# Two token-mixing blocks and a product-key expert layer over 256 tokens

A Trainium2 kernel in Tile, and a series of changes to it. Each change is traced through the code, then its result is given.

Each weight chunk that goes through `weights` is loaded on the sync queue, split into a high part by ScalarE and a low part by VectorE, and used in three TensorE matmuls that accumulate in PSUM. `lin` runs one projection, hands its PSUM result to a consumer, and calls `beside` so that steps of another generator are issued among its matmuls. `block2` interleaves `chain`, which holds the `rwkv` steps and the `mlstm` heads, with the projections listed in `BESIDE`, and `merge` multiplies the projections of the two mixer outputs by the gates `gr` and `gf`. Most large tiles of the two blocks come from `_Slots`, which hands out and takes back tags by size class, and semaphores derived from the traced order of reads and writes order the engines. `experts` fills `W` with activations times gates and then accumulates it against the value weights in `acc`, on top of the residual.

## The inputs

The reference program's inputs, by name, type and shape:

~~~text
x: float32 [1, 256, 1024]
c: float32 [1, 1024]
ctx: float32 [1, 256, 1024]
c_ctx: float32 [1024]
w_mod: float32 [1, 1024, 6144]
b_mod: float32 [1, 6144]
norm1_w: float32 [1, 1024]
w_in: float32 [1, 1024, 3584]
ret_decay_f: float32 [1, 8]
ret_decay_b: float32 [1, 8]
w_ret_out: float32 [1, 1024, 1024]
w_four_out: float32 [1, 512, 1024]
w_branch_gate: float32 [1, 1024, 2048]
b_branch_gate: float32 [1, 2048]
w_out: float32 [1, 1024, 1024]
norm2_w: float32 [1, 1024]
w_up: float32 [1, 1024, 5632]
conv_w: float32 [1, 3, 5632]
conv_b: float32 [1, 5632]
w_down: float32 [1, 2816, 1024]
final_norm_w: float32 [1024]
norm1_g_2: float32 [1, 1024]
w_in_2: float32 [1, 1024, 5896]
rw_mu_2: float32 [1, 1792]
rw_w0_2: float32 [1, 512]
rw_w_up_2: float32 [1, 64, 512]
rw_a0_2: float32 [1, 512]
rw_a_up_2: float32 [1, 64, 512]
rw_g_up_2: float32 [1, 128, 512]
rw_k_k_2: float32 [1, 512]
rw_k_a_2: float32 [1, 512]
rw_r_k_2: float32 [1, 8, 64]
rw_gn_w_2: float32 [1, 512]
rw_gn_b_2: float32 [1, 512]
ml_conv_q_w_2: float32 [1, 4, 512]
ml_conv_q_b_2: float32 [1, 512]
ml_conv_k_w_2: float32 [1, 4, 512]
ml_conv_k_b_2: float32 [1, 512]
ml_b_i_2: float32 [1, 4]
ml_b_f_2: float32 [1, 4]
ml_norm_w_2: float32 [1, 512]
gate_b_2: float32 [1, 2048]
p_rw_2: float32 [1, 512, 1024]
p_ml_2: float32 [1, 512, 1024]
w_out_2: float32 [1, 1024, 1024]
norm2_g_2: float32 [1, 1024]
peer_w_q_2: float32 [1, 1024, 2048]
peer_sub_keys_2: float32 [1, 8, 2, 128, 128]
peer_u_2: float32 [1, 16384, 1024]
peer_v_2: float32 [1, 16384, 1024]
final_g_2: float32 [1024]
~~~

## The kernel

This version passes the check below. Parts that the changes do not touch are left out, as marked.

~~~python
import math
from contextlib import ExitStack
import numpy as np
import concourse.bass as bass
import concourse.tile as tile
from concourse import mybir
from concourse._compat import with_exitstack
F32 = mybir.dt.float32
F32R = mybir.dt.float32r
BF16 = mybir.dt.bfloat16
U32 = mybir.dt.uint32
AF = mybir.ActivationFunctionType
ALU = mybir.AluOpType
AX = mybir.AxisListType
PSUM = bass.MemoryType.PSUM
P = 128
T = 256
D = 1024
KT = D // P
NB = T // P
RH = 8
FFN = 2816
NUP = 11
TOPK = 16
PH = 8
START = "ssssmqmfmqmxnlnnn" + "f" + "hssss" + "c" + "qfqfqf"
HEADS = (27, 29, 31, 32)
NUPS = (11, 11, 11, 11)
BESIDE = (("v", 1), ("o", 1), ("q", 1), ("k", 1), ("g0", 2), ("g1", 2), ("g2", 1), ("g3", 1))
EPS = 1e-6
def _blob(parts):
    cols, off, arrs = {}, 0, []
    for name, a in parts:
        a = np.asarray(a, np.float32)
        full = np.zeros((P, int(np.prod(a.shape[1:]))), np.float32)
        full[: a.shape[0]] = a.reshape(a.shape[0], -1)
        cols[name] = (off, a.shape)
        off += full.shape[1]
        arrs.append(full)
    return np.ascontiguousarray(np.concatenate(arrs, axis=1)), cols
def _consts1():
# ... lines 42 to 50 left out
    for m in range(P):
        if m % 64 < 32:
            rot[m + 32, m] = -1.0
        else:
            rot[m - 32, m] = 1.0
    al = 2 * np.pi * np.outer(t, t) / T
# ... lines 57 to 60 left out
    _DFT = np.ascontiguousarray(np.concatenate([dl[:P], dl[P:], dd], axis=1).astype(np.float32))
    c = np.arange(384)[None, :] - 128 - p[:, None]
    return [
        ("rot", rot), ("cos", cos), ("sin", sin),
        ("toepa", np.maximum(c, 0)), ("toepb", np.maximum(-c, 0)),
        ("ip1", np.tile(t + 1, (P, 1))), ("rev", np.tile(T - t, (P, 1))),
    ]
def _consts2():
# ... lines 69 to 89 left out
    return [
# ... lines 91 to 95 left out
        ("reset", np.tile((t % 64 != 0), (P, 1))),
        ("causal", p[:, None] <= p[None, :]),
    ]
def _cols(v):
    return np.asarray(v).reshape(-1, P).T
# ... lines 101 to 125 left out
def _chunks(w, width=512):
    k, n = w.shape
    return np.ascontiguousarray(w.reshape(k // P, P, n // width, width).transpose(2, 1, 0, 3))
def _layout(i):
# ... lines 130 to 133 left out
    io = np.ascontiguousarray(np.stack([np.eye(P), np.ones((P, P)), np.ones((P, P)), np.tile(np.arange(P), (P, 1))], axis=1).astype(np.float32))
# ... lines 135 to 158 left out
    return a, (v1c, k1c), v2c
def pulls(work, n):
    def f():
        for _ in range(n):
            next(work, None)
    return f
class _Slots:
    def __init__(self, pool, classes):
        self.pool = pool
        self.classes = sorted(classes)
        self.free_ = {c: [f"s{c}_{i}" for i in range(n)] for c, n in classes}
        self.at = {}
    def __call__(self, shape, name, dt=F32):
        n = int(np.prod(shape[1:])) * 4
        c = next(c for c, _ in self.classes if c >= n)
        tag = self.free_[c].pop(0)
        t = self.pool.tile(shape, dt, tag=tag, name=name)
        self.at[name] = (c, tag)
        return t
    def free(self, *names):
        for n in names:
            c, tag = self.at.pop(n)
            self.free_[c].append(tag)
class _Builder:
    def __init__(self, tc, a, v1c, v2c, out, dbg):
        self.tc, self.nc, self.a, self.out, self.dbg = tc, tc.nc, a, out, dbg
        self.v1c, self.v2c = v1c, v2c
        self.busy = False
        self.ahead = []
    def dump(self, name, ap):
        if self.dbg is not None and name in self.dbg:
            self.nc.sync.dma_start(self.dbg[name], ap)
    def ps(self, name, dt=F32):
        return self.pp.tile([P, 512], dt, tag="b", name=name, bufs=4)
    def psd(self, name):
        return self.pp.tile([P, 512], F32, tag="d", name=name, bufs=4)
    def tmp(self, shape, name, dt=F32):
        n = int(np.prod(shape[1:]))
        tag, bufs = next(x[1:] for x in ((64, "t0", 8), (256, "t1", 6), (512, "t2", 4)) if x[0] >= n)
        return self.tp.tile(shape, dt, tag=tag, name=name, bufs=bufs)
    def split(self, src, h, l):
        self.nc.scalar.copy(h, src)
        self.nc.vector.tensor_sub(l, src, h.bitcast(F32))
    def weights(self, src, n=512, kts=2):
        nc = self.nc
        w = kts * n
        v = lambda t: t[:, :w].rearrange("p (k n) -> p k n", k=kts)
        wf = v(self.wp.tile([P, 1024], F32, tag="wf", name="wf", bufs=4))
        wh = v(self.wp.tile([P, 1024], F32R, tag="wh", name="wh", bufs=3))
        wl = v(self.wp.tile([P, 1024], F32R, tag="wl", name="wl", bufs=3))
        nc.sync.dma_start(wf, src)
        self.split(wf, wh, wl)
        return wh, wl
    def mm_b(self, ps, w, xs, k0, kts, c0, start, stop, n=P):
        nc, (xh, xl), (wh, wl) = self.nc, xs, w
        for k in range(kts):
            s, e = start and k == 0, stop and k == kts - 1
            p, q = wh[:, k, c0:c0 + n], wl[:, k, c0:c0 + n]
            nc.tensor.matmul(ps, p, xh[:, k0 + k, :], start=s, stop=False, skip_group_check=True)
            nc.tensor.matmul(ps, p, xl[:, k0 + k, :], start=False, stop=False, skip_group_check=True)
            nc.tensor.matmul(ps, q, xh[:, k0 + k, :], start=False, stop=e, skip_group_check=True)
    def mm_a(self, ps, w, xs, k0, kts, b, n, start, stop):
        nc, (xh, xl), (wh, wl) = self.nc, xs, w
        for k in range(kts):
            s, e = start and k == 0, stop and k == kts - 1
            x, y = xh[:, k0 + k, b * P:(b + 1) * P], xl[:, k0 + k, b * P:(b + 1) * P]
            nc.tensor.matmul(ps, x, wh[:, k, :n], start=s, stop=False)
            nc.tensor.matmul(ps, x, wl[:, k, :n], start=False, stop=False)
            nc.tensor.matmul(ps, y, wh[:, k, :n], start=False, stop=e)
    def lin(self, src, kts, n, bs=(), as_=(), beside=None):
        for _ in self.lin_units(src, kts, n, bs, as_, beside):
            pass
    def lin_units(self, src, kts, n, bs=(), as_=(), beside=None):
        pb = [[self.psd("psb").rearrange("p (a t) -> p a t", a=2) for _ in range(n // 256)] for _ in bs]
        pa = [[self.psd("psa") for _ in range(NB)] for _ in as_]
# ... lines 234 to 266 left out
    def rstd(self, xt, w=None, eps=None, sums=None):
        nc = self.nc
        if sums is None:
            sums = self.squares(xt, w, warm=w is not None)
        for _ in sums:
            pass
        ps = self.pss
        r = self.tmp([P, T], "rstd")
        nc.scalar.activation(r, ps[:, :T], AF.Sqrt, bias=self.eps if eps is None else eps, scale=1.0 / D)
        nc.vector.reciprocal(r, r)
        return r
# ... lines 278 to 289 left out
    def normed(self, xt, r, mul, add):
        h, l = (self.hp.tile([P, KT, T], F32R, tag=i, name="hx" + i) for i in "hl")
        return (h, l), self.norming(xt, r, mul, add, h, l)
    def blob(self, src, cols, name, tag, width, queue=None):
        t = self.cp.tile([P, width], F32, tag=tag, name=name)
        (queue or self.nc.sync).dma_start(t[:, :src.shape[1]], src)
        def get(n):
            o, shp = cols[n]
            w = int(np.prod(shp[1:]))
            ap = t[:shp[0], o:o + w]
            if len(shp) == 3:
                ap = ap.rearrange("p (a b) -> p a b", a=shp[1])
            return ap
        return get
    def rope(self, dst, scale):
        nc = self.nc
        def consume(ps, n0):
            s = self.tmp([P, 2, T], "rs")
            nc.scalar.activation(s, ps, AF.Copy, scale=scale)
            pr = self.ps("psr").rearrange("p (a t) -> p a t", a=2)
            for i in range(2):
# ... lines 311 to 317 left out
    def block1(self, xt):
        nc, tc, a, S = self.nc, self.tc, self.a, self.S
        V = self.V1
        xct = S([P, KT, T], "xct")
        ident, ones = self.ident, self.ones
        cp = self.cp
        cs = cp.tile([P, KT, 2], F32, name="cs")
        nc.scalar.activation(cs, V("cv"), AF.Silu)
        mod = cp.tile([P, 48], F32, name="mod")
        modc = cp.tile([P, 16], F32, name="modc")
        def mod_load(j, k0):
            wf = self.wp.tile([P, 1024], F32, tag="wf", name="wf", bufs=4).rearrange("p (k n) -> p k n", k=2)
            nc.sync.dma_start(wf, a["wmod"][j][:, k0:k0 + 2])
            return wf
        csh = cp.tile([P, KT, 2], F32R, name="csh")
        csl = cp.tile([P, KT, 2], F32R, name="csl")
        self.split(cs, csh, csl)
        def mod_first(j):
            ps = self.ps("psm")
            for k0 in range(0, KT, 2):
                wh, wl = self.weights(a["wmod"][j][:, k0:k0 + 2])
                for k in range(2):
                    x, y = csh[:, k0 + k], csl[:, k0 + k]
                    nc.tensor.matmul(ps[:2], x, wh[:, k], start=k0 + k == 0, stop=False)
                    nc.tensor.matmul(ps[:2], x, wl[:, k], start=False, stop=False)
                    nc.tensor.matmul(ps[:2], y, wh[:, k], start=False, stop=k0 + k == KT - 1)
                if k0 + 2 < KT:
                    yield
            row = self.tmp([2, 512], "mrow")
            nc.scalar.copy(row, ps[:2])
            pt = self.ps("pst").rearrange("p (n c) -> p n c", c=2)
            for n in range(4):
                nc.tensor.transpose(pt[:, n, :], row[:, n * P:(n + 1) * P], ident[:2, :2])
            b = V("bmod")[:, 4 * j:4 * j + 4]
            nc.vector.tensor_add(mod[:, 4 * j:4 * j + 4], pt[:, :4, 0], b)
            nc.vector.tensor_add(modc[:, 4 * j:4 * j + 4], pt[:, :4, 1], b)
            yield
        def mod_rest():
            accs = [S([P, 512], "macc%d" % i) for i in range(2)]
            wf = mod_load(4, 0)
            for j in range(4, 12):
                acc = accs[j % 2]
                for k0 in range(0, KT, 2):
                    w = wf
                    if k0 + 2 < KT:
                        wf = mod_load(j, k0 + 2)
                    elif j < 11:
                        wf = mod_load(j + 1, 0)
                    for k in range(2):
                        if k0 + k == 0:
                            nc.vector.tensor_scalar(acc, w[:, k], cs[:, 0, 0:1], None, op0=ALU.mult)
                        else:
                            nc.vector.scalar_tensor_tensor(acc, w[:, k], cs[:, k0 + k, 0:1], acc, op0=ALU.mult, op1=ALU.add)
                    yield
                pt = self.ps("pst")
                for n in range(4):
                    nc.tensor.matmul(pt[:, n:n + 1], acc[:, n * P:(n + 1) * P], ones[:, 0:1], start=True, stop=True)
                nc.vector.tensor_add(mod[:, 4 * j:4 * j + 4], pt[:, :4], V("bmod")[:, 4 * j:4 * j + 4])
            S.free("macc0", "macc1")
            yield
        rest = mod_rest()
        m1 = cp.tile([P, 2, KT], F32, name="m1")
        def scales(j):
            js = slice(4 * j, 4 * j + 4)
            for i, m in enumerate((mod, modc)):
                nc.vector.scalar_tensor_tensor(m1[:, i, js], m[:, 8 + 4 * j:12 + 4 * j], 1.0, V("n1w")[:, js], op0=ALU.add, op1=ALU.mult)
        first = mod_first(0)
        next(first)
        self.consts()
        lgp = cp.tile([P, 2, 4], F32, name="lgp")
        lgr = cp.tile([P, 2, 8], F32, name="lgr")
        for i, (p, d) in enumerate((("dfp", "dfr"), ("dbp", "dbr"))):
            nc.scalar.activation(lgp[:, i], V(p), AF.Exp)
            nc.scalar.activation(lgr[:, i], V(d), AF.Exp)
        nc.vector.tensor_scalar(lgp, lgp, -1.0, None, op0=ALU.mult)
        nc.vector.tensor_scalar(lgr, lgr, -1.0, None, op0=ALU.mult)
        wl = V("wl")
        wctx = cp.tile([P, 2, 2, 8], F32, name="wctx")
# ... lines 396 to 399 left out
        self.fc = fc = cp.tile([P, KT], F32, name="fc")
        nc.vector.tensor_mul(fc, V("fnw"), V("fnw"))
        nc.scalar.activation(fc, fc, AF.Sqrt, bias=self.eps)
        pulls(first, 3)()
        nc.sync.dma_start(xt, a["xt"])
        r = self.rstd(xt)
        first = mod_first(2)
        pulls(first, 4)()
        scales(0)
        hc = tuple(S([P, KT, T], "hc" + i, F32R) for i in "hl")
        hx, soon = self.normed(xt, r, m1[:, 0], mod[:, 0:8])
        qt = S([P, 4, T], "qt")
        f = S([P, 2, 512], "f")
        def fcopy(ps, b):
            nc.scalar.copy(f[:, b], ps)
        gq = self.lin_units(a["win"][0], KT, 512, bs=[(hx, self.rope(qt, 0.125))])
        gf = self.lin_units(a["win"][6], KT, 512, as_=[(hx, fcopy)])
        second = mod_first(1), mod_first(3)
        work = {"s": soon, "m": second[0], "n": second[1], "q": gq, "f": gf}
        for i in START:
            if i == "x":
                nc.sync.dma_start(xct, a["ct"])
            elif i == "c":
                self.busy = True
# ... lines 424 to 427 left out
            elif i == "l":
                self.C1 = C = self.blob(a["con1"], self.v1c[1], "con1", "blob", self.wid)
            else:
                next(work[i], None)
        late = self.norming(xct, rc, m1[:, 1], modc[:, 0:8], *hc)
        kt = S([P, 4, T], "kt")
        kw = S([P, 2, 2, 512], "kw")
        def kctx(ps, b):
            ps = ps.rearrange("p (h d) -> p h d", h=8)
            for i in range(2):
                nc.vector.tensor_mul(kw[:, i, b].rearrange("p (h d) -> p h d", h=8), ps,
                                     wctx[:, i, b, :, None].to_broadcast([P, 8, 64]))
        units = iter(range(1000))
        def beside():
            n = next(units)
            if n < 12 or n % 2 == 0:
                next(rest, None)
# ... lines 445 to 449 left out
            def copy_to(dst, j=j):
                def f(ps, b):
                    nc.scalar.copy(dst[:, b, j * 512:(j + 1) * 512], ps)
                return f
# ... lines 454 to 468 left out
        stat = cp.tile([P, 2, RH, 2], F32, name="stat")
# ... lines 470 to 502 left out
            def silu(ps, b, j=j):
                nc.scalar.activation(gs[:, b, j * 512:(j + 1) * 512], ps, AF.Silu)
# ... lines 505 to 508 left out
            def gates(ps, n0, j=j):
                for i in range(2):
                    n = 4 * j + n0 + i
                    nc.scalar.activation((gr if n < 8 else gf)[:, n % 8], ps[:, i], AF.Sigmoid, bias=V("bbg")[:, n:n + 1])
# ... lines 513 to 534 left out
        rs = cp.tile([P, 2, RH], F32, name="rs8")
# ... lines 536 to 543 left out
        roh, rol = (self.hp.tile([P, KT, T], F32R, tag=i, name="ro" + i) for i in "hl")
# ... lines 545 to 554 left out
        def half():
            yield beside()
            yield beside()
            for _ in range(2):
                for _ in range(2):
                    next(sums)
                yield beside()
        half = pulls(half(), 1)
        for j in range(2):
            def yout(ps, n0, j=j):
                for i in range(2):
                    n = 4 * j + n0 + i
                    nc.vector.scalar_tensor_tensor(xt[:, n], ps[:, i], mod[:, 16 + n:17 + n], xt[:, n], op0=ALU.mult, op1=ALU.add)
# ... lines 568 to 572 left out
        m2 = cp.tile([P, KT], F32, name="m2")
# ... lines 574 to 578 left out
        def down(j, fh, fl):
            for k in range(2):
                w = self.weights(a["wdn"][j][:, k:k + 1], D, 1)
                for n in range(8):
                    self.mm_b(acc[n // 2][:, n % 2], w, (fh[:, k:k + 1], fl[:, k:k + 1]), 0, 1, n * P,
                              j == 0 and k == 0 and n % 2 == 0, j == NUP - 1 and k == 1)
            S.free("fh%d" % j, "fl%d" % j)
# ... lines 586 to 610 left out
        self.dump("x2", xt)
    def merge(self, beside, gr, gf, one, two):
        nc, S = self.nc, self.S
        for j in range(2):
            def first(ps, n0, j=j):
                n = 4 * j + n0
                nc.vector.tensor_mul(gf[:, n:n + 2], ps, gf[:, n:n + 2])
            self.lin(two[0][j], two[1], 512, bs=[(two[2], first)], beside=beside)
        x = one[2]() if callable(one[2]) else one[2]
        mh = S([P, KT, T], "mh", F32R)
        ml = S([P, KT, T], "ml", F32R)
        for j in range(2):
            def second(ps, n0, j=j):
                n = 4 * j + n0
                nc.vector.tensor_mul(gr[:, n:n + 2], ps, gr[:, n:n + 2])
                nc.vector.tensor_add(gr[:, n:n + 2], gr[:, n:n + 2], gf[:, n:n + 2])
                self.split(gr[:, n:n + 2], mh[:, n:n + 2], ml[:, n:n + 2])
            self.lin(one[0][j], one[1], 512, bs=[(x, second)], beside=beside)
        return mh, ml
    def block2(self, xt, C, V):
        nc, tc, a, S = self.nc, self.tc, self.a, self.S
        gp, f = self.cp, self.V1("fnw")
        fn = gp.tile([P, KT], F32, name="fn")
        nc.vector.tensor_mul(fn, f, V("n1g"))
        hx, soon = self.normed(xt, self.rstd(xt, self.fc, self.eps2), fn, None)
        r = self.rstd(xt)
        pre = {}
        def early():
            for n in ("mq", "mk", "og"):
                pre[n] = S([P, 4, T], n)
            for n in ("gr", "gf"):
                pre[n] = S([P, KT, T], n)
        self.early, self.pre, self.yr = early, pre, None
        chain = self.chain(hx, soon, xt, r, C, V)
        next(chain)
        va = self.va = self.cp.tile([P, 2, 4, P + 1], F32, name="va")
        nc.vector.memset(va[:, :, :, P:], 1.0)
        gr, gf = pre["gr"], pre["gf"]
        def vcopy(ps, b):
            nc.scalar.copy(va[:, b, :, :P], ps.rearrange("p (h d) -> p h d", h=4))
        def osig(ps, n0):
            nc.scalar.activation(pre["og"][:, n0:n0 + 2], ps, AF.Sigmoid)
        def gates(j):
            def f(ps, n0):
                for i in range(2):
                    n = 4 * j + n0 + i
                    nc.scalar.activation((gr if n < 8 else gf)[:, n % 8], ps[:, i], AF.Sigmoid, bias=V("gb")[:, n:n + 1])
            return f
        lins = {
            "q": (a["wml"][0], [(hx, self.ml_conv(pre["mq"], "cqw", "cqb", None, V))], []),
            "k": (a["wml"][1], [(hx, self.ml_conv(pre["mk"], "ckw", "ckb", P ** -0.5, V))], []),
            "v": (a["wml"][2], [], [(hx, vcopy)]),
            "o": (a["wml"][3], [(hx, osig)], []),
        }
        for j in range(4):
            lins["g%d" % j] = (a["wg2"][j], [(hx, gates(j))], [])
        for n, m in BESIDE:
            w, bs, as_ = lins[n]
            self.lin(w, KT, 512, bs=bs, as_=as_, beside=pulls(chain, m))
        while self.yr is None:
            next(chain)
        def last():
            for _ in chain:
                pass
            return self.ym
        mh, ml = self.merge(pulls(chain, 1), gf, gr, (a["pml"], 4, last), (a["prw"], 4, self.yr))
        S.free("yrh", "yrl", "ymh", "yml", "gr", "gf")
        sums = self.squares(xt, last=3, warm=True)
        half = iter([None] * 2 + [sums] * 2)
        def squares():
            s = next(half)
            if s is not None:
                next(s)
                next(s)
        for j in range(2):
            def yout(ps, n0, j=j):
                n = 4 * j + n0
                nc.vector.tensor_add(xt[:, n:n + 2], ps, xt[:, n:n + 2])
            self.lin(a["wo2"][j], KT, 512, bs=[((mh, ml), yout)], beside=squares if j else None)
        self.sums = sums
        S.free("mh", "ml")
        self.dump("x4", xt)
    def chain(self, hx, soon, xt, r, C, V):
        heads = self.mlstm(C, V)
        for i, _ in enumerate(self.rwkv(hx, soon, xt, r, C, V)):
            yield
            if i in HEADS:
                next(heads)
        yield from heads
        yield from self.mlstm_end(V)
    def rwkv(self, hx, soon, xt, r, C, V):
        nc, tc, a, S = self.nc, self.tc, self.a, self.S
        ident, rp = self.ident, self.cp
        omu = rp.tile([P, 14], F32, name="omu")
        nc.vector.tensor_scalar(omu, V("mu"), -1.0, 1.0, op0=ALU.mult, op1=ALU.add)
        def shift(dst, m0):
            def consume(ps, n0):
                for i in range(2):
                    d, m = dst[:, n0 + i], m0 + n0 + i
                    nc.scalar.activation(d, ps[:, i], AF.Copy, scale=omu[:, m:m + 1])
                    nc.vector.scalar_tensor_tensor(d[:, 1:], ps[:, i, :T - 1], V("mu")[:, m:m + 1], d[:, 1:], op0=ALU.mult, op1=ALU.add)
            return consume
        zl = self.tmp([P, 2, T], "zl")
        self.lin(a["wlo"][0], KT, 256, bs=[(hx, shift(zl, 12))], beside=pulls(soon, 4))
        self.early()
        zk = S([P, 4, T], "zk")
        self.lin(a["wrw"][1], KT, 512, bs=[(hx, shift(zk, 4))])
        for k in range(KT):
            nc.vector.scalar_tensor_tensor(xt[:, k], xt[:, k], self.V1("fnw")[:, k:k + 1], r, op0=ALU.mult, op1=ALU.mult)
# ... lines 720 to 722 left out
        z = {}
        first = self.rwkv_first(zl, zk, z, C, V)
        self.lin(a["wrw"][0], KT, 512, bs=[(hx, shift(zr, 0))], beside=pulls(first, 1))
        self.lin(a["wrw"][2], KT, 512, bs=[(hx, shift(zv, 8))], beside=pulls(first, 1))
        for _ in first:
            pass
        lw, at, gt, kk, nr = (z[n] for n in ("lw", "at", "gt", "kk", "nr"))
        self.ml_gates(hx, C, V)
        yield
        kr = S([P, 4, 2, 2, P], "kr")
        bt = S([P, 4, T], "bt")
        bon = S([P, 4, T], "bon")
        oka = rp.tile([P, 4], F32, name="oka")
        nc.vector.tensor_scalar(oka, V("ka"), -1.0, 1.0, op0=ALU.mult, op1=ALU.add)
        pend = rp.tile([P, 4, 4], F32, name="pend")
        sp = lambda x: x.rearrange("p (b t) -> p b t", b=2)
        for n in range(4):
# ... lines 740 to 743 left out
            nc.vector.tensor_sub(pm, cl, lw[:, n])
            nc.scalar.activation(pm, pm, AF.Exp, scale=-c)
            pd = self.tmp([P, T], "pd")
            nc.scalar.activation(pd, cl, AF.Exp, scale=-c)
            nc.scalar.activation(cl, cl, AF.Exp, scale=c)
            nc.vector.tensor_copy(pend[:, n], pd.rearrange("p (c t) -> p c t", c=4)[:, :, 63])
# ... lines 750 to 767 left out
        zs = [self.cp.tile([P, 4, 64], F32, name="zs%d" % i) for i in range(4)]
# ... lines 769 to 795 left out
            def turn():
                for g in range(2):
                    ps = self.ps("pstt").rearrange("p (a t) -> p a t", a=4)
                    for y in range(4):
                        nc.tensor.transpose(ps[:, y], rt[:, 4 * g + y], ident)
                    nc.scalar.copy(tt[:, 4 * g:4 * g + 4], ps)
# ... lines 802 to 900 left out
    def rwkv_first(self, zl, zk, z, C, V):
        nc, a, S = self.nc, self.a, self.S
        lora = self.wp.tile([P, 1024], F32, tag="wf", name="lora", bufs=4)
# ... lines 904 to 930 left out
        nr = self.cp.tile([8, T], F32, name="nr")
# ... lines 932 to 936 left out
    def ml_gates(self, hx, C, V):
        nc, a = self.nc, self.a
        ident, mp = self.ident, self.cp
        ps = self.ps("psi")
        self.mm_b(ps[:8, :T], self.weights(a["wif"][0], 8, KT), hx, 0, KT, 0, True, True, 8)
        zi = self.tmp([8, T], "zi")
        nc.scalar.copy(zi, ps[:8, :T])
        pf = self.ps("psfg")
        nc.tensor.matmul(pf[:4, :T], C("fsel"), zi, start=True, stop=True)
        fg = self.tmp([4, T], "fgate")
        nc.vector.tensor_scalar(fg, pf[:4, :T], V("bf"), None, op0=ALU.add)
        ea = self.tmp([4, T], "ea")
        nc.scalar.activation(ea, fg, AF.Abs)
        nc.scalar.activation(ea, ea, AF.Exp, scale=-1.0)
        nc.scalar.activation(ea, ea, AF.Ln, bias=1.0)
        nc.vector.scalar_tensor_tensor(fg, fg, 0.0, ea, op0=ALU.min, op1=ALU.subtract)
        bc = self.tmp([4, T], "bc")
        nc.vector.tensor_tensor_scan(bc, self.onesrow[:4], fg, 0.0, op0=ALU.mult, op1=ALU.add)
        gr = self.tmp([4, T], "grr")
        nc.vector.scalar_tensor_tensor(gr, zi[:4], V("bi"), bc, op0=ALU.add, op1=ALU.subtract)
        rho = mp.tile([4, T], F32, name="rho")
# ... lines 958 to 960 left out
        gc = mp.tile([P, 2, 2, 4], F32, name="gc")
        ps = self.ps("psgc").rearrange("p (a c) -> p a c", c=4)
        for i, s in enumerate((gr, mm)):
            for b in range(2):
                nc.tensor.transpose(ps[:, 2 * i + b, :], s[:, b * P:(b + 1) * P], ident[:4, :4])
        nc.vector.tensor_copy(gc.rearrange("p a b c -> p (a b) c"), ps[:, :4])
        nc.scalar.activation(gc[:, 1], gc[:, 1], AF.Exp, scale=-1.0)
        self.rho, self.gc = rho, gc
    def ml_conv(self, dst, w, bias, scale, V):
        nc = self.nc
        def consume(ps, n0):
            for i in range(2):
                n = n0 + i
                d = dst[:, n]
                nc.scalar.activation(d, ps[:, i], AF.Identity, bias=V(bias)[:, n:n + 1], scale=V(w)[:, 3, n:n + 1])
                for j in range(3):
                    o = 3 - j
                    nc.vector.scalar_tensor_tensor(d[:, o:], ps[:, i, :T - o], V(w)[:, j, n:n + 1], d[:, o:], op0=ALU.mult, op1=ALU.add)
            d = dst[:, n0:n0 + 2]
            nc.scalar.activation(d, d, AF.Silu)
            if scale is not None:
                nc.vector.tensor_scalar(d, d, scale, None, op0=ALU.mult)
        return consume
    def mlstm(self, C, V):
        nc, tc, a, S = self.nc, self.tc, self.a, self.S
        ident, mp = self.ident, self.cp
        qt, kt, og, va, rho, gc = self.pre["mq"], self.pre["mk"], self.pre["og"], self.va, self.rho, self.gc
        num = self.num = S([P, 2, 4, P], "num")
        den = self.den = mp.tile([P, 2, 4], F32, name="den")
        stat = self.mstat = mp.tile([P, 2, 4, 2], F32, name="mstat")
        for h in range(4):
            pr = self.ps("psrho")
            nc.tensor.matmul(pr[:, :T], C("sel4")[:, h], rho, start=True, stop=True)
            pts = []
            for s in range(2):
                t0 = s * P
                n = T - t0
                e = self.tmp([P, T], "me")
                nc.vector.tensor_scalar(e[:, :n], pr[:, t0:T], gc[:, 0, s, h:h + 1], 0.0, op0=ALU.subtract, op1=ALU.max)
                nc.scalar.activation(e[:, :n], e[:, :n], AF.Exp, scale=-1.0)
                nc.vector.tensor_mul(e[:, :P], e[:, :P], C("causal"))
                ps = self.ps("psms")
                nc.tensor.matmul(ps[:, :n], kt[:, h, t0:t0 + P], qt[:, h, t0:], start=True, stop=True)
                pt = self.tmp([P, T], "mpt")
                nc.vector.tensor_mul(pt[:, :n], ps[:, :n], e[:, :n])
                pts.append(pt)
            for b in range(2):
                po = self.ps("psmo")
                for s in range(b + 1):
                    nc.tensor.matmul(po[:, :P + 1], pts[s][:, (b - s) * P:(b - s) * P + P], va[:, s, h, :], start=s == 0, stop=s == b)
                nc.scalar.activation(den[:, b, h:h + 1], po[:, P:P + 1], AF.Abs)
                bs = self.tmp([P, 6], "mbs")
                nc.vector.bn_stats(bs, po[:, :P])
                nc.vector.bn_aggr(stat[:, b, h], bs)
                nc.scalar.copy(num[:, b, h], po[:, :P])
            yield
        S.free("mq", "mk")
    def mlstm_end(self, V):
        nc, S, ident, mp = self.nc, self.S, self.ident, self.cp
        num, den, stat, og, gc = self.num, self.den, self.mstat, self.pre["og"], self.gc
        ymh = S([P, 4, T], "ymh", F32R)
        yml = S([P, 4, T], "yml", F32R)
        vr = mp.tile([P, 2, 4], F32, name="vr")
        for h in (1, 3):
            hs = slice(h - 1, h + 1)
            d, r = den[:, :, hs], vr[:, :, hs]
            nc.vector.tensor_max(d, d, gc[:, 1, :, hs])
            nc.vector.reciprocal(d, d)
            nc.vector.tensor_mul(r, stat[:, :, hs, 1], d)
            nc.vector.tensor_mul(r, r, d)
            nc.scalar.activation(r, r, AF.Sqrt, bias=self.eps_ml)
            nc.vector.reciprocal(r, r)
            nc.vector.tensor_mul(r, r, d)
            for g in (h - 1, h):
                for b in range(2):
                    nc.vector.tensor_scalar(num[:, b, g], num[:, b, g], stat[:, b, g, 0:1], vr[:, b, g:g + 1], op0=ALU.subtract, op1=ALU.mult)
                ps = self.ps("pstm2")
                for b in range(2):
                    nc.tensor.transpose(ps[:, b * P:(b + 1) * P], num[:, b, g], ident)
                nc.vector.scalar_tensor_tensor(og[:, g], ps[:, :T], V("mnw")[:, g:g + 1], og[:, g], op0=ALU.mult, op1=ALU.mult)
                self.split(og[:, g], ymh[:, g], yml[:, g])
            yield
        S.free("num")
        self.dump("yml", og)
        S.free("og")
        self.ym = ymh, yml
    def residual(self, xt):
        nc = self.nc
        self.acc = [[self.ps("acc") for _ in range(2)] for _ in range(NB)]
        for b in range(NB):
            for k in range(KT):
                nc.tensor.matmul(self.acc[b][k // 4][:, k % 4 * P:(k % 4 + 1) * P], xt[:, k, b * P:(b + 1) * P], self.ident,
                                 start=k % 4 == 0, stop=False, skip_group_check=True)
    def k2(self, shape, name, dt=F32):
        return self.kp.tile(shape, dt, tag="k", name=name, bufs=6)
    def ksm(self, shape, name, dt=F32):
        return self.kp.tile(shape, dt, tag="m", name=name, bufs=8)
# ... lines 1058 to 1060 left out
        def best(v, i, x):
            nc.vector.max(v[:, 0:8], x)
            nc.vector.max_index(i[:, 0:8], v[:, 0:8], x)
            nc.vector.match_replace(x, v[:, 0:8], x, neg)
            nc.vector.max(v[:, 8:16], x)
            nc.vector.max_index(i[:, 8:16], v[:, 8:16], x)
# ... lines 1067 to 1104 left out
    def experts(self, th, tl):
        nc, a, kp = self.nc, self.a, self.kp
        ident, iota = self.ident, self.iota
        W = self.bp.tile([P, P, T], F32, name="W")
        self.pick = [kp.tile([P, 3, PH, TOPK], F32, tag="pick", name="pick%d" % b, bufs=3) for b in range(NB)]
# ... lines 1110 to 1112 left out
        late = []
        def settle(keep=0):
            while len(late) > keep:
                late.pop(0)()
        def put(ps):
            n, t0 = self.n, 4 * self.m
            if t0 < T:
                nc.scalar.activation(W[:, n:n + 2, t0:], ps[:, :, t0:], AF.Gelu)
            if t0:
                g = self.k2([P, 2, T], "g")[:, :, :t0]
                nc.scalar.activation(g, ps[:, :, :t0], AF.Gelu)
                nc.vector.tensor_mul(W[:, n:n + 2, :t0], W[:, n:n + 2, :t0], g)
            self.n += 2
        def up(between=None):
            n = self.un
            self.un += 1
            w = self.weights(a["put"][n], P, KT)
            if between is not None:
                between()
            settle()
            if n % 2 == 0:
                self.ups = self.psd("psu").rearrange("p (a t) -> p a t", a=2)
            ps = self.ups
            self.mm_b(ps[:, n % 2], w, (th, tl), 0, KT, 0, n % 2 == 0, True)
            if n % 2:
                late.append(lambda: put(ps))
        def onehot(m):
            p = pt[4 * m // P]
            ts = slice(4 * m % P, 4 * m % P + 4)
            q1 = self.k2([P, 4, P], "q1")
            q2 = self.k2([P, 4, P], "q2")
            for i in range(4):
                t = 4 * m % P + i
                nc.vector.tensor_scalar(q1[:, i], iota, p[:, 0, t:t + 1], p[:, 2, t:t + 1], op0=ALU.is_equal, op1=ALU.mult)
            nc.vector.tensor_tensor(q2, iota[:, None, :].to_broadcast([P, 4, P]), p[:, 1, ts, None].to_broadcast([P, 4, P]), op=ALU.is_equal)
            return q1, q2
        def gates(q1, q2):
            ps = self.psd("psg").rearrange("p (a t) -> p a t", a=4)
            for i in range(4):
                nc.tensor.matmul(ps[:, i], q2[:, i], q1[:, i], start=True, stop=True)
            def put():
                n, t0 = self.n, 4 * self.m
                v = W[:, :, t0:t0 + 4].rearrange("p i t -> p t i")
                if n:
                    nc.vector.tensor_mul(v[:, :, :n], ps[:, :, :n], v[:, :, :n])
                if n < P:
                    nc.scalar.copy(v[:, :, n:], ps[:, :, n:])
                self.m += 1
            return put
        todo = []
        def beside():
            while todo:
                if next(todo[0], 0) is None:
                    return
                todo.pop(0)
        for j in range(4):
            def cq(ps, n0):
                nc.scalar.copy(q[n0 // 2], ps)
            q = [self.k2([P, 2, T], "pq") for _ in range(2)]
            self.lin(a["wq"][j], KT, 512, bs=[((th, tl), cq)], beside=beside)
            while todo:
                beside()
            up()
            sk = self.wp.tile([P, 1024], F32, tag="wf", name="sk", bufs=4)[:, :512].rearrange("p (a t) -> p a t", a=4)
            nc.sync.dma_start(sk, a["skt"][:, 4 * j:4 * j + 4])
            for b in range(NB):
                ps = self.psd("psco").rearrange("p (a t) -> p a t", a=4)
# ... lines 1180 to 1184 left out
            for i in range(1, NUPS[j]):
                up(beside if i % 4 != 3 else None)
        while todo:
            up(beside)
        pt = []
        for b in range(NB):
            ps = self.psd("pspt").rearrange("p (a t) -> p a t", a=4)
            for i in range(3):
                nc.tensor.transpose(ps[:, i], self.pick[b][:, i].rearrange("p h k -> p (h k)"), ident)
            pt.append(kp.tile([P, 3, P], F32, tag="pick", name="pickt%d" % b, bufs=3))
            nc.scalar.copy(pt[b], ps[:, :3])
        G = T // 4
        q = onehot(0)
        up()
        up()
        left = P - 2 - self.un
        for m in range(G):
            def step(m=m):
                nonlocal q
                r, q = q, onehot(m + 1) if m + 1 < G else None
                settle()
                late.append(gates(*r))
            for i in range((m + 1) * left // G - m * left // G):
                up(step if i == 0 else None)
        while self.un < P:
            up()
        acc = self.acc
        ws = []
        def out(n, b, w, wv):
            (wh, wl), (vh, vl) = w, wv
            x, y = (z[:, n % 2, b * P:(b + 1) * P] for z in (wh, wl))
            for c in range(2):
                cs = slice(c * 512, (c + 1) * 512)
                nc.tensor.matmul(acc[b][c], x, vh[:, 0, cs], start=False, stop=False, skip_group_check=True)
                nc.tensor.matmul(acc[b][c], x, vl[:, 0, cs], start=False, stop=False, skip_group_check=True)
                nc.tensor.matmul(acc[b][c], y, vh[:, 0, cs], start=False, stop=n == P - 1, skip_group_check=True)
        for n in range(P):
            if n % 2 == 0:
                w = tuple(self.k2([P, 2, T], i, F32R) for i in ("wwh", "wwl"))
                self.split(W[:, n:n + 2], *w)
            ws.append((n, w, self.weights(a["pv"][n][:, None], D, 1)))
            settle()
            if n < P - 3:
                n, w, wv = ws.pop()
                for b in range(NB):
                    out(n, b, w, wv)
        fg = self.wp.tile([P, 1024], F32, tag="wf", name="fg", bufs=4)
        nc.sync.dma_start(fg, a["fg"].to_broadcast([P, D]))
        for b in range(NB):
            for n, w, wv in ws:
                out(n, b, w, wv)
            ss = self.ksm([P, 2], "ss")
            o = [self.k2([P, 512], "o") for _ in range(2)]
            f = [fg[:, c * 512:(c + 1) * 512] for c in range(2)]
            for c in range(2):
                nc.scalar.activation(o[1], acc[b][c], AF.Square, accum_out=ss[:, c:c + 1])
                if b == 0 and c == 0:
                    nc.scalar.activation(self.warm, ss[:, :1], AF.Sqrt)
            nc.vector.tensor_mul(o[0], acc[b][0], f[0])
            r = self.ksm([P, 1], "r")
            nc.vector.tensor_add(r, ss[:, 0:1], ss[:, 1:2])
            nc.scalar.activation(r, r, AF.Sqrt, bias=self.eps, scale=1.0 / D)
            nc.vector.reciprocal(r, r)
            if b:
                nc.scalar.activation(o[0], o[0], AF.Copy, scale=r)
            else:
                nc.vector.tensor_scalar(o[0], o[0], r, None, op0=ALU.mult)
            nc.vector.scalar_tensor_tensor(o[1], acc[b][1], r, f[1], op0=ALU.mult, op1=ALU.mult)
            for c, q in enumerate((nc.scalar if b else nc.sync, nc.sync)):
                q.dma_start(self.out[0, b * P:(b + 1) * P, c * 512:(c + 1) * 512], o[c])
@with_exitstack
def tile_blocks(ctx, tc, a, v1c, v2c, out, dbg=None):
    nc = tc.nc
    k = _Builder(tc, a, v1c, v2c, out, dbg)
    gp = k.gp = ctx.enter_context(tc.tile_pool(name="g", bufs=1))
    k.hp = ctx.enter_context(tc.tile_pool(name="h", bufs=1))
    k.wp = ctx.enter_context(tc.tile_pool(name="wp", bufs=1))
    k.pp = ctx.enter_context(tc.tile_pool(name="pp", bufs=1, space=PSUM))
    for n, v in (("eps", EPS), ("eps_gn", 64e-5), ("eps_ml", 1e-5), ("eps2", EPS * EPS)):
        t = gp.tile([P, 1], F32, name=n)
        nc.vector.memset(t, v)
        setattr(k, n, t)
    io = gp.tile([P, 4, P], F32, name="io")
    k.consts = lambda: nc.sync.dma_start(io, a["io"])
    k.ident, k.ones, k.onesrow = io[:, 0], io[:, 1], io[:, 1:3].rearrange("p a t -> p (a t)")
    k.iota = io[:, 3]
    k.warm = gp.tile([P, 1], F32, name="warm")
    with ExitStack() as c0:
        k.cp = c0.enter_context(tc.tile_pool(name="cb", bufs=1))
        k.S = _Slots(c0.enter_context(tc.tile_pool(name="s", bufs=1)), [(2048, 7), (4096, 12), (8192, 6)])
        k.tp = c0.enter_context(tc.tile_pool(name="t", bufs=1))
        wid = max(a["con1"].shape[1], a["cv2"].shape[1])
        k.wid = wid
        k.V1 = k.blob(a["vec1"], v1c[0], "vec1", "vec1", a["vec1"].shape[1])
        xt = k.S([P, KT, T], "xt")
        k.block1(xt)
        C = V = k.blob(a["cv2"], v2c, "cv2", "blob", wid, nc.gpsimd)
        k.block2(xt, C, V)
        r = k.rstd(xt, sums=k.sums)
        k.residual(xt)
        (th, tl), work = k.normed(xt, r, V("n2g"), None)
        for i in range(3):
            k.ahead.append(k.weights(a["wq"][0][:, 2 * i:2 * i + 2]))
            pulls(work, 2 if i < 2 else KT)()
    with ExitStack() as c1:
        k.bp = c1.enter_context(tc.tile_pool(name="w", bufs=1))
        k.kp = c1.enter_context(tc.tile_pool(name="k", bufs=1))
        k.experts(th, tl)
def kernel(**inputs):
    import concourse.bacc as _bacc
    from concourse.bass_utils import run_bass_kernel_spmd as _run
    nc = _bacc.Bacc("TRN2", target_bir_lowering=False, num_devices=1)
    arrays, v1c, v2c = _layout(inputs)
    aps = {n: nc.dram_tensor(f"in_{n}_dram", v.shape, mybir.dt.from_np(v.dtype), kind="ExternalInput").ap()
           for n, v in arrays.items()}
    out = nc.dram_tensor("out_0_dram", (1, T, D), F32, kind="ExternalOutput").ap()
    with tile.TileContext(nc) as tc:
        tile_blocks(tc, aps, v1c, v2c, out)
    r = _run(nc, [{f"in_{n}_dram": v for n, v in arrays.items()}], core_ids=[0])
    return r.results[0]["out_0_dram"]
~~~

## The check

Each version is built for the chip and then run in the instruction-level simulator with its race detector on. The run must end, and the outputs must be finite and agree with the reference within bounds. A version can fail by a data race (a PSUM bank conflict among them), a semaphore race, a deadlock, NaN or inf, wrong values, a read of memory that it has not written, or a refusal by the build. The simulator fills memory that was never written with NaN and refuses most reads of bytes that still belong to an earlier tile. Tile gives a tile its slot at its first write; tiles of one tag take their slots in the order in which the code first writes them, while other ready work may be reordered; a deadlock over slots is found when the kernel is built.

## Change 1, to the kernel above

This one passes the check and is taken as given; some later changes start from it.

~~~diff
--- before.py
+++ after.py
@@ -664,12 +664,15 @@
         }
         for j in range(4):
             lins["g%d" % j] = (a["wg2"][j], [(hx, gates(j))], [])
-        for n, m in BESIDE:
-            w, bs, as_ = lins[n]
-            self.lin(w, KT, 512, bs=bs, as_=as_, beside=pulls(chain, m))
+        def mixing(which):
+            for n, m in which:
+                w, bs, as_ = lins[n]
+                self.lin(w, KT, 512, bs=bs, as_=as_, beside=pulls(chain, m))
+        mixing(BESIDE[:6])
         while self.yr is None:
             next(chain)
         def last():
+            mixing(BESIDE[6:])
             for _ in chain:
                 pass
             return self.ym
@@ -691,13 +694,8 @@
         S.free("mh", "ml")
         self.dump("x4", xt)
     def chain(self, hx, soon, xt, r, C, V):
-        heads = self.mlstm(C, V)
-        for i, _ in enumerate(self.rwkv(hx, soon, xt, r, C, V)):
-            yield
-            if i in HEADS:
-                next(heads)
-        yield from heads
-        yield from self.mlstm_end(V)
+        yield from self.rwkv(hx, soon, xt, r, C, V)
+        yield from self.mlstm(C, V)
     def rwkv(self, hx, soon, xt, r, C, V):
         nc, tc, a, S = self.nc, self.tc, self.a, self.S
         ident, rp = self.ident, self.cp
@@ -985,9 +983,12 @@
         nc, tc, a, S = self.nc, self.tc, self.a, self.S
         ident, mp = self.ident, self.cp
         qt, kt, og, va, rho, gc = self.pre["mq"], self.pre["mk"], self.pre["og"], self.va, self.rho, self.gc
-        num = self.num = S([P, 2, 4, P], "num")
-        den = self.den = mp.tile([P, 2, 4], F32, name="den")
-        stat = self.mstat = mp.tile([P, 2, 4, 2], F32, name="mstat")
+        num = S([P, 2, 4, P], "num")
+        ymh = S([P, 4, T], "ymh", F32R)
+        yml = S([P, 4, T], "yml", F32R)
+        den = mp.tile([P, 2, 4], F32, name="den")
+        vr = mp.tile([P, 2, 4], F32, name="vr")
+        stat = mp.tile([P, 2, 4, 2], F32, name="mstat")
         for h in range(4):
             pr = self.ps("psrho")
             nc.tensor.matmul(pr[:, :T], C("sel4")[:, h], rho, start=True, stop=True)
@@ -1014,14 +1015,8 @@
                 nc.vector.bn_aggr(stat[:, b, h], bs)
                 nc.scalar.copy(num[:, b, h], po[:, :P])
             yield
-        S.free("mq", "mk")
-    def mlstm_end(self, V):
-        nc, S, ident, mp = self.nc, self.S, self.ident, self.cp
-        num, den, stat, og, gc = self.num, self.den, self.mstat, self.pre["og"], self.gc
-        ymh = S([P, 4, T], "ymh", F32R)
-        yml = S([P, 4, T], "yml", F32R)
-        vr = mp.tile([P, 2, 4], F32, name="vr")
-        for h in (1, 3):
+            if h % 2 == 0:
+                continue
             hs = slice(h - 1, h + 1)
             d, r = den[:, :, hs], vr[:, :, hs]
             nc.vector.tensor_max(d, d, gc[:, 1, :, hs])
@@ -1040,7 +1035,7 @@
                 nc.vector.scalar_tensor_tensor(og[:, g], ps[:, :T], V("mnw")[:, g:g + 1], og[:, g], op0=ALU.mult, op1=ALU.mult)
                 self.split(og[:, g], ymh[:, g], yml[:, g])
             yield
-        S.free("num")
+        S.free("mq", "mk", "num")
         self.dump("yml", og)
         S.free("og")
         self.ym = ymh, yml
~~~

## Change 2, on top of change 1

~~~diff
--- before.py
+++ after.py
@@ -668,11 +668,11 @@
             for n, m in which:
                 w, bs, as_ = lins[n]
                 self.lin(w, KT, 512, bs=bs, as_=as_, beside=pulls(chain, m))
-        mixing(BESIDE[:6])
+        mixing(BESIDE[:5])
         while self.yr is None:
             next(chain)
         def last():
-            mixing(BESIDE[6:])
+            mixing(BESIDE[5:])
             for _ in chain:
                 pass
             return self.ym
~~~

The change issues five projections of `BESIDE` instead of six before `merge`, leaving `g1`, `g2` and `g3` to be issued from `last`. Two things are to be checked: whether all eight blocks of `gr` are written before the `first` consumers in `merge` multiply by them, and whether `self.yr` and the inputs of `mlstm` are complete wherever `chain` is pulled under the new count.

The call passes `gf, gr` for the parameters `gr, gf`, so inside `merge` the name `gf` is the outer `gr`. `gates(0)` writes its blocks 0 to 3 and `gates(1)` its blocks 4 to 7. `BESIDE[:5]` is `v`, `o`, `q`, `k`, `g0`, so blocks 4 to 7 have no writer when `merge` starts. Its first loop runs both values of `j` before `one[2]()` calls `last`. At `j=1`, `nc.vector.tensor_mul(gf[:, n:n + 2], ps, gf[:, n:n + 2])` has `n` of 4 or more and reads bytes of the outer `gr` that still belong to an earlier tile of that 8192-byte slot.

A second fault follows it: `g1`, issued from `last`, would put sigmoids over the products. It is traced after the read and is met later.

`while self.yr is None:` still stands before the `merge` call, so `self.yr` is set. `v`, `o`, `q` and `k` are the first four entries with unchanged pulls, so the inputs of `mlstm` are written as required. The read of the outer `gr` in `first` is refused.

Verdict: it reads memory that it has not written, or goes out of bounds.

Result: the version read memory that it had not written, or went out of bounds.

~~~text
RuntimeError: Attempt to read data for sbuf tensor gr_5485 (id: 714) accessed memory that's potentially conflicting with
  - o_1243 (line 175, id: 204)
~~~

## Change 3, on top of change 1

~~~diff
--- before.py
+++ after.py
@@ -24,9 +24,8 @@
 TOPK = 16
 PH = 8
 START = "ssssmqmfmqmxnlnnn" + "f" + "hssss" + "c" + "qfqfqf"
-HEADS = (27, 29, 31, 32)
 NUPS = (11, 11, 11, 11)
-BESIDE = (("v", 1), ("o", 1), ("q", 1), ("k", 1), ("g0", 2), ("g1", 2), ("g2", 1), ("g3", 1))
+BESIDE = (("v", 1), ("o", 1), ("q", 1), ("k", 2), ("g0", 2), ("g1", 2), ("g2", 1), ("g3", 1))
 EPS = 1e-6
 def _blob(parts):
     cols, off, arrs = {}, 0, []
@@ -672,7 +671,6 @@
         while self.yr is None:
             next(chain)
         def last():
-            mixing(BESIDE[6:])
             for _ in chain:
                 pass
             return self.ym
~~~

The change deletes `HEADS`, raises the pulls beside the `k` projection from one to two, and removes the `mixing(BESIDE[6:])` call from `last`. Two things are to be checked: whether `gr` and `gf` are both fully written before `merge` multiplies by them, and whether the faster pulling keeps `mlstm` from starting before `mq`, `mk` and `va` are written.

`gates(j)` writes block `n % 8` with `n = 4 * j + n0 + i`, into `gr` for `n < 8` and into `gf` otherwise. `mixing(BESIDE[:6])` issues `v`, `o`, `q`, `k`, `g0`, `g1`, so `gr` gets all eight blocks. Ahead of `second`, `gf` is written only by `g2` and `g3`, and the deleted line was the only call that issued them. The call hands `gf` to `merge` as its parameter `gr`. The first loop multiplies the outer `gr` and is sound. After `last`, `second` runs `nc.vector.tensor_mul(gr[:, n:n + 2], ps, gr[:, n:n + 2])` and reads the outer `gf`, which nothing has written by then. Its slot comes from the six 8192-byte tags that `block1` drew from too, so those bytes belong to an earlier tile.

`HEADS` has no reader in the version it starts from. `va`, `og` and `mq` come from the entries before `k`, so the added pulls concern `mk` alone. Whatever step `chain` reaches beside `k`, neither `rwkv` nor `mlstm` is handed a `gates` consumer, so no pull count supplies `gf`. The multiplication in `second` reads unwritten memory.

Verdict: it reads memory that it has not written, or goes out of bounds.

Result: the version read memory that it had not written, or went out of bounds.

~~~text
RuntimeError: Attempt to read data for sbuf tensor gf_5486 (id: 715) accessed memory that's potentially conflicting with
  - gr_1663 (line 174, id: 272)
~~~

## Change 4, to the kernel above

~~~diff
--- before.py
+++ after.py
@@ -353,10 +353,9 @@
             nc.vector.tensor_add(modc[:, 4 * j:4 * j + 4], pt[:, :4, 1], b)
             yield
         def mod_rest():
-            accs = [S([P, 512], "macc%d" % i) for i in range(2)]
+            acc = S([P, 512], "macc")
             wf = mod_load(4, 0)
             for j in range(4, 12):
-                acc = accs[j % 2]
                 for k0 in range(0, KT, 2):
                     w = wf
                     if k0 + 2 < KT:
@@ -373,7 +372,7 @@
                 for n in range(4):
                     nc.tensor.matmul(pt[:, n:n + 1], acc[:, n * P:(n + 1) * P], ones[:, 0:1], start=True, stop=True)
                 nc.vector.tensor_add(mod[:, 4 * j:4 * j + 4], pt[:, :4], V("bmod")[:, 4 * j:4 * j + 4])
-            S.free("macc0", "macc1")
+            S.free("macc")
             yield
         rest = mod_rest()
         m1 = cp.tile([P, 2, KT], F32, name="m1")
@@ -384,6 +383,10 @@
         first = mod_first(0)
         next(first)
         self.consts()
+        pulls(first, 3)()
+        nc.sync.dma_start(xt, a["xt"])
+        first = mod_first(2)
+        next(first)
         lgp = cp.tile([P, 2, 4], F32, name="lgp")
         lgr = cp.tile([P, 2, 8], F32, name="lgr")
         for i, (p, d) in enumerate((("dfp", "dfr"), ("dbp", "dbr"))):
~~~

The change gives `mod_rest` one accumulator `macc` instead of two, and adds an earlier finish of `mod_first(0)`, an `xt` load and a start of `mod_first(2)`, keeping the later copies. Two things are to be checked: whether `acc` is overwritten only after the matmuls of the previous `j` have read it, and whether the repeated `xt` load and `mod_first(2)` leave correct `xt`, `mod` and `modc` for their readers.

`acc` is one [P, 512] tile. For each `j` the generator traces eight VectorE updates of it, then four matmuls that read its four 128-column slices, and only then the `tensor_scalar` of the next `j` that overwrites it. The tracked dependency makes that write wait for the four reads, and what the matmuls wait for is traced ahead of it, so no circle forms. Two accumulators only allowed overlap. `S.free("macc")` names the tile that was taken.

`mod_first` yields after chunks 0, 2 and 4 and once at its end, four times in all. `next(first)` and the new `pulls(first, 3)()` therefore finish `mod_first(0)`, after `self.consts()` has loaded the `ident` that its transposes read. The new `next(first)` starts `mod_first(2)`, and the old `pulls(first, 3)()` finishes it. The old second `mod_first(2)` gets four pulls and rewrites columns 8 to 11 of `mod` and `modc` with the same values before `scales(0)` reads them. The second `xt` load is ordered after the first, brings the same `a["xt"]`, and precedes `self.rstd(xt)`.

Verdict: it passes the check.

Result: the version passed the check.

## Change 5, to the kernel above

~~~diff
--- before.py
+++ after.py
@@ -664,12 +664,15 @@
         }
         for j in range(4):
             lins["g%d" % j] = (a["wg2"][j], [(hx, gates(j))], [])
-        for n, m in BESIDE:
-            w, bs, as_ = lins[n]
-            self.lin(w, KT, 512, bs=bs, as_=as_, beside=pulls(chain, m))
+        def mixing(which):
+            for n, m in which:
+                w, bs, as_ = lins[n]
+                self.lin(w, KT, 512, bs=bs, as_=as_, beside=pulls(chain, m))
+        mixing(BESIDE[:6])
         while self.yr is None:
             next(chain)
         def last():
+            mixing(BESIDE[6:])
             for _ in chain:
                 pass
             return self.ym
~~~

The change issues the first six projections of `BESIDE` before `merge` and the last two, `g2` and `g3`, from `last`, leaving `chain` and `HEADS` as they were. Two things are to be checked: whether `gf` is fully written before the `second` consumers in `merge` read it, and whether the heads that `chain` interleaves under the new pull counts find `mq`, `mk` and `va` written.

The call `self.merge(pulls(chain, 1), gf, gr, ...)` makes the outer `gr` the operand of `first` and the outer `gf` the operand of `second`. `g0` and `g1` lie in `BESIDE[:6]`, so all eight blocks of `gr` are written before `merge`. `x = one[2]()` stands between the two loops and calls `last`, which begins with `mixing(BESIDE[6:])`. `g2` and `g3` cover `n` from 8 to 15, the eight blocks of `gf`, and touch no block of `gr`, so the products stay. `second` is traced after both.

The first six entries keep their order and pull counts, and `chain` is unchanged, so up to `g1` each head falls where it does in the passing kernel. `v`, `o`, `q` and `k` are among those six, so any head pulled later, by `while self.yr is None:`, by the first loop or in `last`, finds `va`, `mq` and `mk` written. `last` drains `chain` before `merge` takes `mh` and `ml`, so `_Slots` sees the same sequence of requests.

Verdict: it passes the check.

Result: the version passed the check.

## Change 6, on top of change 5

~~~diff
--- before.py
+++ after.py
@@ -672,7 +672,6 @@
         while self.yr is None:
             next(chain)
         def last():
-            mixing(BESIDE[6:])
             for _ in chain:
                 pass
             return self.ym
~~~

The change removes the `mixing(BESIDE[6:])` call from `last`, which then only drains `chain` and returns `self.ym`. Two things are to be checked: whether draining `chain` there still completes `ymh` and `yml` before `merge` uses them, and whether all eight blocks of `gf` are written before the `second` consumers multiply by them.

`last` keeps `for _ in chain:`, which runs the generator to its end. That end is `mlstm_end`, which splits `og` into `ymh` and `yml` for all four heads and sets `self.ym` before it returns. `merge` calls `last` through `one[2]()` ahead of its second loop, so both tiles are complete when the second loop's matmuls use them.

`gates(j)` chooses `gf` only for `n >= 8`, which needs `j` of 2 or 3, so `g2` and `g3` are its only writers ahead of `second`. `BESIDE[:6]` ends with `g1`, and the deleted `mixing(BESIDE[6:])` was the one line that issued the last two. `self.merge(pulls(chain, 1), gf, gr, ...)` binds the outer `gf` to the parameter `gr`. The first loop uses the other tile, which `g0` and `g1` filled. In the second loop, `nc.vector.tensor_mul(gr[:, n:n + 2], ps, gr[:, n:n + 2])` at `j=0` is then the first instruction to touch the outer `gf`, and it reads it. The slot is one of six 8192-byte tags also used by `block1`, so the bytes belong to an earlier tile.

Verdict: it reads memory that it has not written, or goes out of bounds.

Result: the version read memory that it had not written, or went out of bounds.

~~~text
RuntimeError: Attempt to read data for sbuf tensor gf_5486 (id: 715) accessed memory that's potentially conflicting with
  - gr_1663 (line 175, id: 272)
~~~
